# A change to a kernel

A Trainium2 kernel in raw Bass for eight cores. Each change is traced through the code before it is run; then its result is given, and at the end why.

## The inputs

From the reference program:

~~~python
D_MODEL = 1024
BATCH = 16
SEQ = 2048
DEPTH = 2
HEAD_DIM_A = 64
N_HEADS_A = 6
D_A = N_HEADS_A * HEAD_DIM_A
HEAD_DIM_B = 96
N_HEADS_B = 4
D_B = N_HEADS_B * HEAD_DIM_B
POOL_WINDOWS = (2, 4, 8, 16)
N_GROUPS_C = len(POOL_WINDOWS)
GROUP_DIM_C = 64
D_C = N_GROUPS_C * GROUP_DIM_C
D_MIX = D_A + D_B + D_C
D_IN = 2 * D_A + 2 * D_B + D_C
CONV_WIDTH = 31
CHUNK = 128
D_FF = ((8 * D_MODEL // 3 + 255) // 256) * 256
RMS_EPS = 1e-6
LN_EPS = 1e-5
kernel_name = "hybrid_conv_gmlp_pool_block"
def setup_inputs(seed: int = 0) -> dict:
    key = jax.random.key(seed)
    ks = jax.random.split(key, 20)
    n = lambda k, shape, s: jax.random.normal(k, shape, jnp.float32) * s
    L = DEPTH
    return {
        "x": n(ks[0], (BATCH, SEQ, D_MODEL), 1.0),
        "norm1_g": 1.0 + n(ks[1], (L, D_MODEL), 0.02),
        "w_in": n(ks[2], (L, D_MODEL, D_IN), D_MODEL ** -0.5),
        "conv_w": n(ks[3], (L, CONV_WIDTH, D_A), CONV_WIDTH ** -0.5),
        "conv_b": n(ks[4], (L, D_A), 0.01),
        "conv_ln_g": 1.0 + n(ks[5], (L, D_A), 0.02),
        "conv_ln_b": n(ks[6], (L, D_A), 0.01),
        "w_pw": n(ks[7], (L, D_A, D_A), D_A ** -0.5),
        "sg_ln_g": 1.0 + n(ks[8], (L, D_B), 0.02),
        "sg_ln_b": n(ks[9], (L, D_B), 0.01),
        "w_s": n(ks[10], (L, N_HEADS_B, CHUNK, CHUNK), CHUNK ** -0.5),
        "b_s": 1.0 + n(ks[11], (L, N_HEADS_B, CHUNK), 0.02),
        "w_pool": n(ks[12], (L, N_GROUPS_C, GROUP_DIM_C, GROUP_DIM_C), GROUP_DIM_C ** -0.5),
        "pool_scale": 1.0 + n(ks[13], (L, D_C), 0.02),
        "w_out": n(ks[14], (L, D_MIX, D_MODEL), D_MIX ** -0.5),
        "norm2_g": 1.0 + n(ks[15], (L, D_MODEL), 0.02),
        "w_gate_up": n(ks[16], (L, D_MODEL, 2 * D_FF), D_MODEL ** -0.5),
        "w_down": n(ks[17], (L, D_FF, D_MODEL), D_FF ** -0.5),
        "final_g": 1.0 + n(ks[18], (D_MODEL,), 0.02),
    }
~~~

## The kernel

This version passes the check below. Parts that the changes do not touch are left out, as marked.

~~~python
import numpy as np
import concourse.bass as bass
import concourse.mybir as mybir
from concourse.bass_utils import run_bass_kernel_spmd
F32 = mybir.dt.float32
BF16 = mybir.dt.bfloat16
AF = mybir.ActivationFunctionType
ALU = mybir.AluOpType
D = 1024
S = 2048
NT = 512
NJ = S // NT
NTC = S // 128
DA = 384
# ... lines 15 to 20 left out
CW = 31
ZH = 16
W = ZH + NT
NB = S // 32
NG = DA // 4
# ... lines 26 to 28 left out
CHUNKS = [(0, 6), (6, 6), (12, 6), (18, 4)]
LASTC = len(CHUNKS) - 1
# ... lines 31 to 40 left out
class Count:
    def __init__(self, nc, name, values, step=1):
        self.sem = nc.alloc_semaphore(name)
        self.step = step
        self.n = 0
        self.known = bool(values.get("complete"))
        self.values = values.setdefault(name, {})
    def up(self, *event):
        self.n += self.step
        self.values[event] = self.n
        return self.sem
    def at(self, *event):
        return self.values[event] if self.known else self.values.get(event, self.step)
# ... lines 54 to 70 left out
        return i, self.counts[name].sem, self.counts[name].at("bank", *prev)
# ... lines 72 to 76 left out
def build_pass(nseq, L, values):
    nc = bass.Bass("TRN2", target_bir_lowering=False)
    def din(name, shape):
        return nc.dram_tensor(name, list(shape), F32, kind="ExternalInput").ap()
    x_d = din("x", [nseq, S, D])
    norm1_g_d = din("norm1_g", [L, D])
    w_in_d = din("w_in", [L, D, DIN])
    conv_w_d = din("conv_w", [L, CW, DA])
# ... lines 85 to 91 left out
    b_s_d = din("b_s", [L, 4, 128])
    w_pool_d = din("w_pool", [L, 4, 64, 64])
    pool_scale_d = din("pool_scale", [L, DC])
    w_out_d = din("w_out", [L, D, D])
    norm2_g_d = din("norm2_g", [L, D])
    w_gu_d = din("w_gate_up", [L, D, 2 * DFF])
    w_down_d = din("w_down", [L, DFF, D])
    final_g_d = din("final_g", [D])
# ... lines 100 to 105 stand in the diff
        nbytes = int(np.prod(shape[1:])) * (4 if dt == F32 else 2)
        nbytes = (nbytes + 31) // 32 * 32
        c = cur if at is None else at
        off = c[0]
        c[0] += nbytes
        assert c[0] <= (top if at is None else at[1]), (name, c, top)
        return nc.alloc_sbuf_tensor_at(name, list(shape), dt, offset=off)
# ... lines 113 to 125 left out
    rsd = alloc("rsd", [128, 3, 16], F32)
# ... lines 127 to 134 left out
    rD = region(12288)
# ... lines 136 to 139 left out
    hT = alloc("hT", [128, NJ, 8, NT], BF16, rH())
# ... lines 141 to 145 left out
    cst[0] = alloc("c_lo", [128, 32, NG], F32, c)
# ... lines 147 to 149 left out
    w_out = alloc("w_out_sb", [128, 8, D], BF16, c)
    cA = [c[0], c[1]]
    yst = [alloc("yst%d" % i, [128, 4, DA], BF16, cA) for i in range(2)]
    ctk = [alloc("ct0", [128, 4, DA], F32, c), alloc("ct1", [128, 4, DA], F32, rC())]
# ... lines 154 to 159 stand in the diff
    ug = alloc("ug", [128, 3, NT], BF16, c)
    sg = [alloc("sg%d" % i, [128, DA], F32, rT(1536 * i)) for i in range(2)]
    junk = alloc("junk", [128, D], BF16, rD(1024))
# ... lines 163 to 174 left out
    hb_main = [alloc("hb%d" % i, [128, D], BF16, c) for i in range(4)]
# ... lines 176 to 183 left out
    hbB = alloc("hbB", [128, D], BF16, c)
# ... lines 185 to 198 left out
    pvst = [alloc("pvst%d" % i, [32, 128], F32, c) for i in range(L)]
    wlF = alloc("wlF", [128, L, NG], F32, c)
    bank = [nc.alloc_psum_tensor("bank%d" % i, [128, 512], F32) for i in range(8)]
    bankb = [b[:].bitcast(BF16) for b in bank]
    pe_ = Count(nc, "pe", values)
    dv_ = Count(nc, "dve", values)
    ac_ = Count(nc, "act", values)
    gp_ = Count(nc, "pool", values)
# ... lines 207 to 215 stand in the diff
    d_bs = Count(nc, "dma_bs", values, 16 * 6)
    d_cb = Count(nc, "dma_cb", values, 16 * 4)
    d_ws = Count(nc, "dma_ws", values, 16)
    d_gf = Count(nc, "dma_gf", values, 16)
    d_wag = Count(nc, "dma_wag", values, 16)
    d_wuvz = [Count(nc, "dma_wuvz%d" % i, values, 16) for i in range(3)]
# ... lines 222 to 232 stand in the diff
        if l > 0:
            return (s, l - 1)
        return (s - 1, L - 1) if s > 0 else None
    def next_of(s, l):
        if l + 1 < L:
# ... lines 238 to 251 stand in the diff
    def lead_of(s, l):
        return 4 if s == 0 and l == 0 else 10 if l > 0 else 5
    def late_fold(s, l):
        return s == 0 and l == 0
    def pvc(l, i):
        return pv[:, l, i:i + 1]
    def y_pieces(e, j, parts, sem):
        for b in parts:
            for c4 in range(4):
                i0 = 1 + 16 * j + b
                e.dma_start(out=pbuf[32 * c4:32 * c4 + 32, i0:i0 + 13:4, :],
                            in_=yst[j % 2][32 * b:32 * b + 32, :, c4 * NG:(c4 + 1) * NG]).then_inc(sem, 16)
# ... lines 264 to 271 stand in the diff
                (conv_ln_b_d[l], PV_LNB, 3), (pool_scale_d[l], PV_PS, 2), (sg_ln_g_d[l], PV_SGG, 3),
                (sg_ln_b_d[l], PV_SGB, 3)]
        for src, r0, nr in srcs:
            e.dma_start(out=pvst[l][r0:r0 + nr, :], in_=src.rearrange("(r c) -> r c", c=128)).then_inc(
                d_par[l].sem, 16)
    def tensor_engine(e):
        def group(*name):
            i, sem, v = BK.take(*name)
            if sem is not None:
# ... lines 281 to 287 left out
        def norm_tr(tag, tc):
            i = group("T", tag, tc)
            if hb_on_act(tag, tc):
                e.wait_ge(ac_.sem, ac_.at("hb", tag, tc))
            else:
                e.wait_ge(gp_.sem, gp_.at("hb", tag, tc))
            for k in range(8):
                ins = e.transpose(bankb[i][:, k * 128:(k + 1) * 128], hb_of(tag, tc)[:, k * 128:(k + 1) * 128], identb[:])
# ... lines 296 to 302 stand in the diff
                    e.wait_ge(d_wag.sem, d_wag.at(s, l))
                run(bank[i][:, 0:DA], [(hT[:, j, k, q * 128:(q + 1) * 128], w_ag[:, k, h * DA:(h + 1) * DA])
# ... lines 305 to 331 left out
        def fold_w(s, l):
            e.wait_ge(d_wo.sem, d_wo.at(s, l))
            e.wait_ge(ac_.sem, ac_.at("bank", "plT", s, l))
            for h in range(2):
# ... lines 336 to 340 left out
                for m in range(2):
                    i = group("wc", s, l, h, m)
                    run(bank[i][:], [(wplT[:, m, :], w_out[:, 6 + m, hc])]).then_inc(pe_.up("wc", s, l, h, m), 1)
        def spatial(s, l, j):
            e.wait_ge(ac_.sem, ac_.at("vn", s, l, j, 3))
# ... lines 346 to 352 left out
        def conv(s, l, n):
# ... lines 354 to 356 left out
            if n == 0:
                for j in range(NJ):
                    e.wait_ge(d_p[j].sem, d_p[j].at(s, l))
                e.wait_ge(d_ph.sem, d_ph.at(s, l))
# ... lines 361 to 401 left out
        def ya_tr(s, l, j):
            e.wait_ge(ac_.sem, ac_.at("cn", s, l, j, 3))
# ... lines 404 to 409 left out
        def out_proj(s, l, tc):
            j, q = tc // 4, tc % 4
            if q == 0:
# ... lines 413 to 419 stand in the diff
                    if n == 5 and q == 0 and h == 0:
                        e.wait_ge(ac_.sem, ac_.at("bank", "YA", s, l, j, 2))
                    ins = e.matmul(bank[i][:], hT[:, j, k, q * 128:(q + 1) * 128], w_out[:, k, h * 512:(h + 1) * 512],
                                   start=(n == 0), stop=(n == 7))
                ins.then_inc(pe_.up("wo", s, l, tc, h), 1)
        def gate_up(s, l, f, j):
            fp, half = f // 2, f % 2
            sl = fp % NRING
            fc = slice(half * 128, half * 128 + 128)
# ... lines 429 to 435 stand in the diff
                    pe_.up(nm, s, l, f, j), 1)
        def down(s, l, ci, tc):
            f0, nf = CHUNKS[ci]
            tok = slice(tc * 128, (tc + 1) * 128)
            if tc == 0:
                e.wait_ge(d_wd.sem, d_wd.at(s, l, ci))
            if tc % 4 == 0:
                e.wait_ge(dv_.sem, dv_.at("bank", "up", s, l, f0 + nf - 1, tc // 4))
# ... lines 444 to 465 left out
        for s, l in SL:
            t1 = (1, s, l)
            first = s == 0 and l == 0
            lead = lead_of(s, l)
            if first:
                for tc in range(4):
                    norm_tr(t1, tc)
# ... lines 473 to 475 left out
                for n in range(3, 7):
# ... lines 477 to 483 stand in the diff
                        taps(1, n)
                if first and tc == 6:
# ... lines 486 to 494 stand in the diff
            ya_tr(s, l, 0)
            spatial(s, l, NJ - 1)
            t2 = (2, s, l)
            for tc in range(NTC):
# ... lines 499 to 517 stand in the diff
                    for j in range(NJ):
                        for f in range(f0, f0 + nf):
                            gate_up(s, l, f, j)
# ... lines 521 to 527 stand in the diff
    def vector_engine(e):
        def norm_put(tag, tc):
            j, q = tc // 4, tc % 4
            if tag == (1, 0, 0) and tc == 8:
                e.wait_ge(d_ck.sem, d_ck.at("out"))
            g = pv[:, tag[2], (PV_G1 if tag[0] == 1 else PV_G2):][:, 0:8]
            e.wait_ge(pe_.sem, pe_.at("T", tag, tc))
            e.tensor_tensor(out=hT[:, j, :, q * 128:(q + 1) * 128],
# ... lines 536 to 541 stand in the diff
                if j >= 2:
                    e.wait_ge(d_p[j - 2].sem, d_p[j - 2].at(s, l))
                elif j == 0 and prev_of(s, l) is not None:
                    e.wait_ge(pe_.sem, pe_.at("dn", *prev_of(s, l), LASTC, NTC - 1, 1))
            e.wait_ge(ac_.sem, ac_.at("bank", "g", s, l, tc))
            e.wait_ge(pe_.sem, pe_.at("a", s, l, tc))
            e.tensor_tensor(out=yst[j % 2][:, q, :], in0=sg[tc % 2][:], in1=bank[BK("a", s, l, tc)][:, 0:DA],
                            op=ALU.mult).then_inc(BK.free("dve", "a", s, l, tc), 1)
        def ln_stats(buf, src, ready, done):
            for q in range(4):
                e.wait_ge(*ready(q))
                e.bn_stats(out=buf[:, q, 0:6], in_=src[:, q, :]).then_inc(dv_.up("bn", *done, q), 1)
# ... lines 554 to 559 left out
            e.tensor_scalar(out=buf[:, :, 9:10], in0=buf[:, :, 6:7], scalar1=-1.0, scalar2=None,
                            op0=ALU.mult).then_inc(dv_.up("st", *done), 1)
        def ln_v(s, l, j):
            if j > 0:
                e.wait_ge(ac_.sem, ac_.at("vn", s, l, j - 1, 3))
            elif prev_of(s, l) is not None:
                e.wait_ge(ac_.sem, ac_.at("vn", *prev_of(s, l), NJ - 1, 3))
            ln_stats(lnv, vg, lambda q: (ac_.sem, ac_.at("bank", "v", s, l, j, q)), ("lnv", s, l, j))
        def ln_a(s, l, j):
            e.wait_ge(d_ct[j].sem, d_ct[j].at(s, l))
            if j > 0:
                e.wait_ge(ac_.sem, ac_.at("cn", s, l, j - 1, 3))
            ln_stats(lna, ctk[j % 2], lambda q: (d_ct[j].sem, d_ct[j].at(s, l)), ("lna", s, l, j))
        def gate_b(s, l, j):
            for c in range(3):
                e.wait_ge(pe_.sem, pe_.at("s", s, l, j, c))
                out = hT[:, j, 3 + c, :].rearrange("p (q t) -> p q t", t=128)
                e.scalar_tensor_tensor(out=out, in0=bank[BK("s", s, l, j, c)][:].rearrange("p (q t) -> p q t", t=128),
                                       scalar=pvc(l, PV_SGG + c),
                                       in1=bT[:, c, :].unsqueeze(1).broadcast_to([128, 4, 128]),
                                       op0=ALU.mult, op1=ALU.add).then_inc(BK.free("dve", "s", s, l, j, c), 1)
            e.wait_ge(ac_.sem, ac_.at("bank", "u", s, l, j, 2))
            for c in range(3):
                e.wait_ge(dv_.sem, dv_.at("bank", "s", s, l, j, c))
                e.tensor_tensor(out=hT[:, j, 3 + c, :], in0=hT[:, j, 3 + c, :], in1=ug[:, c, :], op=ALU.mult).then_inc(
                    dv_.up("yb", s, l, j, c), 1)
        def conv_put(s, l, n):
# ... lines 587 to 593 left out
            src = bank[BK("cv", s, l, n)][:].rearrange("p (g b) -> p b g", b=NB)
# ... lines 595 to 603 left out
            e.wait_ge(ac_.sem, ac_.at("bank", "z", s, l, j, 1))
# ... lines 605 to 643 left out
            e.wait_ge(gp_.sem, gp_.at("rstd", tag, tc))
# ... lines 645 to 652 left out
        for i in range(2):
            e.wait_ge(d_wl[i].sem, d_wl[i].at())
        e.tensor_copy(out=wl4[:], in_=wlF[:]).then_inc(dv_.up("wl4"), 1)
        e.wait_ge(gp_.sem, gp_.at("identF"))
        e.wait_ge(gp_.sem, gp_.at("band0"))
        for c4 in range(4):
            ps = slice(32 * c4, 32 * c4 + 32)
            e.tensor_copy(out=band[ps, 33:65], in_=identF[ps, 32 * c4:32 * c4 + 32]).then_inc(dv_.up("band"), 1)
        def taps_put(l, n):
            w = min(5, 64 - 5 * n)
            e.wait_ge(pe_.sem, pe_.at("ck", l, n))
            e.tensor_copy(out=ck[l][:, 5 * n:5 * n + w, :].rearrange("p i g -> p (i g)"),
                          in_=bank[BK("ck", l, n)][:, 0:w * NG]).then_inc(BK.free("dve", "ck", l, n), 1)
# ... lines 666 to 680 left out
        e.wait_ge(dv_.sem, dv_.at("bank", "pv", 0))
# ... lines 682 to 688 left out
        for s, l in SL:
            t1 = (1, s, l)
            first = s == 0 and l == 0
            lead = lead_of(s, l)
            if first:
                for tc in range(4):
                    norm_put(t1, tc)
# ... lines 696 to 698 left out
            for tc in range(NTC):
# ... lines 700 to 706 stand in the diff
                        taps_put(1, n)
# ... lines 708 to 712 left out
            for j in range(NJ):
# ... lines 714 to 733 left out
                if j == NJ - 1:
                    ln_a(s, l, 1)
                pool_finals(s, l, j)
            gate_b(s, l, NJ - 1)
            t2 = (2, s, l)
            for tc in range(NTC):
                for h in range(2):
# ... lines 741 to 748 stand in the diff
                order = [(f, j) for f in range(f0, f0 + nf) for j in range(NJ)]
# ... lines 750 to 766 stand in the diff
                        if slot >= 4:
                            for h in range(2):
# ... lines 769 to 780 stand in the diff
                    for tc in range(NTC):
                        for h in range(2):
                            add_x(tc, h, "dn", s, l, ci, tc, h)
            if nx is None:
                final(s, 15)
    def scalar_engine(e):
        def square(tag, tc):
            kind = tag[0] % 3
            if tag[0] == 3:
                rest = hT[:, tc // 4, 2 * (tc % 4):2 * (tc % 4) + 2, :].rearrange("p k t -> p (k t)")
            elif edge(tag) and tc >= 7:
# ... lines 792 to 797 stand in the diff
                    e.wait_ge(pe_.sem, pe_.at("T", tag, hb_prev(tag, tc)))
# ... lines 799 to 805 stand in the diff
            if edge(tag) and tc >= 7:
                e.wait_ge(pe_.sem, pe_.at("T", tag, tc - 2))
            e.activation(out=hb_of(tag, tc)[:], in_=x[:, tc, :], func=AF.Copy,
                         scale=rsd[:, tag[0], tc:tc + 1]).then_inc(ac_.up("hb", tag, tc), 1)
# ... lines 810 to 815 stand in the diff
                e.wait_ge(dv_.sem, dv_.at("bank", "a", s, l, tc - 2))
            elif tc == 0:
                if prev_of(s, l) is not None:
                    e.wait_ge(pe_.sem, pe_.at("dn", *prev_of(s, l), LASTC, NTC - 1, 1))
# ... lines 820 to 835 left out
        def fold_w(s, l):
            for h in range(2):
                hc = slice(h * 512, (h + 1) * 512)
                e.wait_ge(pe_.sem, pe_.at("wa", s, l, h, 2))
                for ic in range(3):
                    e.activation(out=w_out[:, ic, hc], in_=bank[BK("wa", s, l, h, ic)][:], func=AF.Copy).then_inc(
                        BK.free("act", "wa", s, l, h, ic), 1)
                for m in range(2):
                    e.wait_ge(pe_.sem, pe_.at("wc", s, l, h, m))
                    e.activation(out=w_out[:, 6 + m, hc], in_=bank[BK("wc", s, l, h, m)][:], func=AF.Copy).then_inc(
                        BK.free("act", "wc", s, l, h, m), 1)
        def uvz(s, l, j):
            if j > 0:
                e.wait_ge(ac_.sem, ac_.at("vn", s, l, j - 1, 3))
# ... lines 850 to 857 left out
            if j > 0:
# ... lines 859 to 861 left out
                e.wait_ge(ac_.sem, ac_.at("zhalo", s, l, j))
# ... lines 863 to 877 left out
                e.wait_ge(dv_.sem, dv_.at("yb", s, l, j - 1, 2))
# ... lines 879 to 897 left out
        def expand(r):
            if r == 0:
                e.wait_ge(dv_.sem, dv_.at("stg0"))
                e.wait_ge(dv_.sem, dv_.at("bank", "ck", 0, 12))
# ... lines 902 to 905 left out
            e.activation(out=stg[r % 2][96:128, :, :, 96:128],
                         in_=ck[0][96:128, :, 24 * r:24 * r + 24].rearrange("p (s t) g -> p g s t", t=32),
                         func=AF.Copy).then_inc(ac_.up("xp", r), 1)
        def toe_write(r):
            e.wait_ge(dv_.sem, dv_.at("xp", r, 2))
            e.wait_ge(ac_.sem, ac_.at("xp", r))
# ... lines 912 to 914 left out
        def expand_later(n):
# ... lines 916 to 920 left out
            for c4 in range(4):
                ps = slice(32 * c4, 32 * c4 + 32)
                e.activation(out=stgC[n % 3][ps, :, :, 32 * c4:32 * c4 + 32],
                             in_=ckG[ps, :, 4 * n:4 * n + 4].rearrange("p (s t) g -> p g s t", t=32),
                             func=AF.Copy).then_inc(ac_.up("xp1", n, c4), 1)
        def taps_put(n):
            e.wait_ge(pe_.sem, pe_.at("ck", 1, n))
            e.activation(out=ck[1][:, 5 * n:5 * n + 5, :].rearrange("p i g -> p (i g)"),
                         in_=bank[BK("ck", 1, n)][:, 0:5 * NG], func=AF.Copy).then_inc(BK.free("act", "ck", 1, n), 1)
# ... lines 930 to 932 left out
        for s, l in SL:
            t1 = (1, s, l)
            first = s == 0 and l == 0
            if first:
# ... lines 937 to 941 left out
                hb_act(t1, 3)
# ... lines 943 to 946 left out
                sq_first(s, 5)
# ... lines 948 to 955 stand in the diff
                        sq_first(s, nt)
                        if hb_on_act(t1, nt):
                            hb_act(t1, nt)
# ... lines 959 to 963 left out
                if first and tc in (3, 6, 10, 13):
# ... lines 965 to 973 stand in the diff
            ya_put(s, l, 0)
            cn_apply(s, l, 1)
            t2 = (2, s, l)
            e.wait_ge(dv_.sem, dv_.at("yc", s, l, NJ - 1))
# ... lines 978 to 990 stand in the diff
            for ci, (f0, nf) in enumerate(CHUNKS):
                order = [(f, j) for f in range(f0, f0 + nf) for j in range(NJ)]
                if ci == LASTC:
                    order = [(f, j) for j in range(NJ) for f in range(f0, f0 + nf)]
                for f, j in order:
                    e.wait_ge(pe_.sem, pe_.at("gate", s, l, f, j))
                    if n >= 2:
                        e.wait_ge(dv_.sem, dv_.at("bank", "up", s, l, *hist[n - 2]))
                    hist.append((f, j))
# ... lines 1000 to 1021 stand in the diff
            e.wait_ge(ac_.sem, ac_.at("sq", tag, tc))
            e.tensor_scalar(out=rsd[:, kind, tc:tc + 1], in0=ssq[:, kind, tc:tc + 1], scalar1=RMS_EPS, scalar2=None,
                            op0=ALU.add).then_inc(gp_.up("ms", tag, tc), 1)
            e.wait_ge(gp_.sem, gp_.at("ms", tag, tc))
            e.tensor_tensor(out=rsd[:, kind, tc:tc + 1], in0=rsd[:, kind, tc:tc + 1], in1=mhalf[:, 0:1],
                            op=ALU.pow).then_inc(gp_.up("rstd", tag, tc), 1)
        def ln_scale(name, buf, s, l, j):
# ... lines 1029 to 1032 left out
            e.tensor_tensor(out=buf[:, :, 9:10], in0=buf[:, :, 9:10], in1=buf[:, :, 8:9],
                            op=ALU.mult).then_inc(gp_.up(name, s, l, j), 1)
        def hb_scale(tag, tc):
            rstd(tag, tc)
            if hb_on_act(tag, tc):
                return
            e.wait_ge(gp_.sem, gp_.at("rstd", tag, tc))
            if edge(tag) and tc >= 7:
                e.wait_ge(pe_.sem, pe_.at("T", tag, tc - 2))
            e.tensor_scalar(out=hb_of(tag, tc)[:], in0=x[:, tc, :], scalar1=rsd[:, tag[0], tc:tc + 1], scalar2=None,
                            op0=ALU.mult).then_inc(gp_.up("hb", tag, tc), 1)
# ... lines 1044 to 1052 left out
        def load_pw(s, l):
            e.memset(wpl[:], 0.0).then_inc(gp_.up("wpl0", s, l), 1)
            e.dma_start(out=wpw[:], in_=w_pw_d[l].rearrange("(k p) c -> p k c", p=128)).then_inc(d_wpw.up(s, l), 16)
            e.wait_ge(gp_.sem, gp_.at("wpl0", s, l))
            d_wpl.up(s, l)
            for g in range(4):
                m, h = g // 2, g % 2
                e.dma_start(out=wpl[64 * h:64 * h + 64, m, 64 * h:64 * h + 64], in_=w_pool_d[l, g]).then_inc(
                    d_wpl.sem, 16)
        def y_half(s, l):
            e.wait_ge(dv_.sem, dv_.at("bank", "a", s, l, NTC - 1))
            d_ph.up(s, l)
            y_pieces(e, NJ - 1, (2, 3), d_ph.sem)
        def load_wout(s, l):
            d_wo.up(s, l)
            for k0, k1 in ((0, 3), (6, 8), (3, 6)):
# ... lines 1069 to 1074 stand in the diff
            d_ring[sl].up(s, l, fp)
            for t in range(2):
                e.dma_start(out=ring[sl][:, t], in_=wv[:, :, t * DFF + 256 * fp:t * DFF + 256 * fp + 256]).then_inc(
                    d_ring[sl].sem, 16)
        def load_wd(s, l, ci):
            f0, nf = CHUNKS[ci]
            e.dma_start(out=wd[:, 0:nf, :],
                        in_=w_down_d[l, f0 * 128:(f0 + nf) * 128, :].rearrange("(f p) n -> p f n", p=128)).then_inc(
                d_wd.up(s, l, ci), 16)
# ... lines 1084 to 1086 left out
        e.wait_ge(gp_.sem, gp_.at("band0"))
        e.affine_select(out=identF[:], in_=onesF[:], pattern=[[-1, 128]], compare_op=ALU.is_equal, fill=0.0, base=0,
# ... lines 1089 to 1094 stand in the diff
        for m in range(2):
            e.iota(invc[:, m, :], [[1, ZH]], base=1, channel_multiplier=0,
                   allow_small_or_imprecise_dtypes=True).then_inc(gp_.up("iota"), 1)
        e.wait_ge(gp_.sem, gp_.at("mhalf"))
        for s, l in SL:
            t1 = (1, s, l)
            pr = prev_of(s, l)
            if pr is None:
                for tc in range(0, 4, 2):
                    rstd(t1, tc)
                    rstd(t1, tc + 1)
                    e.wait_ge(gp_.sem, gp_.at("rstd", t1, tc))
                    e.tensor_scalar(out=hb_of(t1, tc)[:], in0=x[:, tc, :], scalar1=rsd[:, 1, tc:tc + 1], scalar2=None,
                                    op0=ALU.mult).then_inc(gp_.up("hb", t1, tc), 1)
                load_ws(s, l)
                e.memset(pbuf[:, 0, :], 0.0).then_inc(gp_.up("pad", s, l), 1)
                for tc in range(4, 9):
                    hb_scale(t1, tc)
                load_win_uvz(s, l)
                for tc in range(9, NTC):
                    hb_scale(t1, tc)
            else:
# ... lines 1117 to 1123 stand in the diff
                    e.wait_ge(pe_.sem, pe_.at("T", t1, NTC - 1))
# ... lines 1125 to 1131 stand in the diff
                    e.wait_ge(d_out[i].sem, d_out[i].at(s - 1, NTC - 2 + i))
            e.memset(zc[:, :, 0:ZH], 0.0).then_inc(gp_.up("zhalo", s, l), 1)
            e.affine_select(out=wsT[:], in_=wsT[:], pattern=[[0, 4], [1, 128]], compare_op=ALU.is_ge, fill=0.0, base=0,
                            channel_multiplier=-1).then_inc(gp_.up("wsT", s, l), 1)
# ... lines 1136 to 1141 stand in the diff
                ln_scale("lnv", lnv, s, l, j)
# ... lines 1143 to 1159 stand in the diff
                e.wait_ge(d_ct[3].sem, d_ct[3].at(s, l))
                load_win_uvz(*nx)
                if l + 1 < L and s == 0:
                    e.wait_ge(ac_.sem, ac_.at("cn", s, l, NJ - 1, 3))
# ... lines 1164 to 1166 left out
                else:
                    load_win_ag(*nx)
            for ci, (f0, nf) in enumerate(CHUNKS):
                if ci < LASTC:
                    for fp in range(f0 // 2, (f0 + nf) // 2):
                        if fp + NRING < NFP:
# ... lines 1173 to 1193 stand in the diff
                e.wait_ge(d_tw[n // 6 % 2].sem, d_tw[n // 6 % 2].at(n // 6))
            if s == 0 and l > 0 and n == 0:
# ... lines 1196 to 1201 left out
        def y_move(s, l, j):
            e.wait_ge(dv_.sem, dv_.at("bank", "a", s, l, 4 * j + 3))
            d_p[j].up(s, l)
            y_pieces(e, j, (0, 1, 2, 3) if j < NJ - 1 else (0, 1), d_p[j].sem)
# ... lines 1206 to 1213 stand in the diff
            for b in range(4):
                for c4 in range(4):
                    i0 = 16 * (j % 2) + b
                    e.dma_start(out=ctk[j % 2][32 * b:32 * b + 32, :, c4 * NG:(c4 + 1) * NG],
                                in_=cst[j // 2][32 * c4:32 * c4 + 32, i0:i0 + 13:4, :]).then_inc(d_ct[j].sem, 16)
        def b_load(s, l):
            d_bs.up(s, l)
            for c, r0, n, h in BSROWS:
                e.dma_start(out=bT[r0:r0 + n, c, :], in_=b_s_d[l, h].partition_broadcast(n)).then_inc(d_bs.sem, 16)
            d_cb.up(s, l)
            for c4 in range(4):
                e.dma_start(out=cbT[32 * c4:32 * c4 + 32, :],
# ... lines 1226 to 1239 stand in the diff
                e.wait_ge(pe_.sem, pe_.at("dn", *pr, LASTC, NTC - 1, 1))
# ... lines 1241 to 1255 stand in the diff
                c_move(s, l, j)
            if l + 1 < L and s == 0:
# ... lines 1258 to 1260 left out
                for n in range(24):
                    e.wait_ge(ac_.sem, ac_.at("xp1", n, 3))
                    e.dma_start(out=toe_d[1, n], in_=stgC[n % 3][:].rearrange("p g s t -> p (g s t)")).then_inc(
                        d_tw1[n % 3].up(n), 16)
            if l + 1 == L:
                e.wait_ge(ac_.sem, ac_.at("cn", s, l, NJ - 1, 3))
                e.dma_start(out=gFB[:], in_=final_g_d.partition_broadcast(128)).then_inc(d_gf.up(s), 16)
                for tc in range(NTC):
                    e.wait_ge(dv_.sem, dv_.at("fin", s, tc))
# ... lines 1270 to 1276 stand in the diff
        block.tensor(tensor_engine)
# ... lines 1278 to 1283 left out
    values = {}
# ... lines 1285 to 1309 left out
~~~

## The check

Each version is built for the chip and then run in the instruction-level simulator with its race detector on. The run must end, and the outputs must be finite and agree with the reference within bounds. A version can fail by a data race, a semaphore race, a deadlock, NaN or inf, wrong values, a read of memory that it has not written, or a refusal by the build. The simulator fills memory that was never written with NaN and refuses most reads of bytes that still belong to an earlier tile.

## Change 1, to the kernel above

~~~diff
--- before.py
+++ after.py
@@ -100,6 +100,7 @@
     out_d = nc.dram_tensor("out", [nseq, S, D], F32, kind="ExternalOutput").ap()
     toe_d = nc.dram_tensor("toe_scratch", [L, 24, 128, 1024], BF16).ap()
     ck_d = nc.dram_tensor("ck_scratch", [L, 128, 64 * NG], BF16).ap()
+    wo_d = nc.dram_tensor("wo_scratch", [L, 128, 8 * D], BF16).ap()
     top = nc.sbuf_top
     cur = [(nc.sbuf_base + 31) // 32 * 32]
     def alloc(name, shape, dt, at=None):
@@ -154,6 +155,9 @@
     wsT = alloc("wsT", [128, 4, 128], BF16, c)
     cbT = alloc("cbT", [128, NG], F32, c)
     act = alloc("act", [128, 6, S], BF16, rA())
+    gB = alloc("gB", [128, D], F32, rD(8192))
+    c = rD()
+    hb_more = [alloc("hbm%d" % i, [128, D], BF16, c) for i in range(4)]
     c = rD()
     vg = alloc("vg", [128, 4, DB], F32, c)
     vn = alloc("vn", [128, 4, DB], BF16, c)
@@ -207,9 +211,10 @@
     counts = {"pe": pe_, "dve": dv_, "act": ac_, "pool": gp_}
     BK = Banks(values, counts)
     d_x = [Count(nc, "dma_x%d" % i, values, 16) for i in range(NTC)]
+    d_x0 = [Count(nc, "dma_x_first%d" % i, values, 16) for i in range(NTC)]
     d_out = [Count(nc, "dma_out%d" % i, values, 16) for i in range(2)]
     d_par = [Count(nc, "dma_par%d" % l, values, 16 * 7) for l in range(L)]
-    d_wl = [Count(nc, "dma_wl%d" % i, values, 16 * 2) for i in range(2)]
+    d_wl = [Count(nc, "dma_wl%d" % i, values, 16 * 4) for i in range(2)]
     d_tw = [Count(nc, "dma_toewr%d" % i, values, 16) for i in range(2)]
     d_tw1 = [Count(nc, "dma_toewr1_%d" % i, values, 16) for i in range(3)]
     d_ck = Count(nc, "dma_ck", values, 16)
@@ -222,11 +227,14 @@
     d_wpw = Count(nc, "dma_wpw", values, 16)
     d_wpl = Count(nc, "dma_wpl", values, 16 * 4)
     d_wo = Count(nc, "dma_wo", values, 16 * 3)
+    d_wf = [Count(nc, "dma_wfold%d" % i, values, 16) for i in range(2)]
     d_p = [Count(nc, "dma_p%d" % i, values, 16 * (16 if i < NJ - 1 else 8)) for i in range(NJ)]
     d_ph = Count(nc, "dma_p_half", values, 16 * 8)
     d_ct = [Count(nc, "dma_ct%d" % i, values, 16 * 16) for i in range(NJ)]
     d_toe = [Count(nc, "dma_toe%d" % i, values, 16) for i in range(NTOE)]
     d_ring = [Count(nc, "dma_ring%d" % i, values, 32) for i in range(NRING)]
+    d_g = Count(nc, "dma_g", values, 16)
+    d_h = [Count(nc, "dma_h%d" % i, values, 16) for i in range(4)]
     d_wd = Count(nc, "dma_wd", values, 16)
     SL = [(s, l) for s in range(nseq) for l in range(L)]
     def prev_of(s, l):
@@ -238,14 +246,20 @@
             return (s, l + 1)
         return (s + 1, 0) if s + 1 < nseq else None
     def hb_of(tag, tc):
+        if tag[0] == 2:
+            return (hb_main + hb_more)[tc % 8]
         return hb_edge[tc % 2] if edge(tag) else hb_main[tc % 4]
     def hb_prev(tag, tc):
         back = 2 if edge(tag) else 4
         return tc - back if tc >= back else None
     def edge(tag):
         return tag[0] == 1 and tag[2] == 0 and tag[1] > 0
+    def by_dma(tag):
+        return tag[0] == 2 or tag[0] == 1 and tag[2] > 0
+    def hb_ring(tag):
+        return 8 if tag[0] == 2 else 4
     def hb_on_act(tag, tc):
-        return tc % 2 == 1 if tag[0] == 1 else tc % 4 == 3
+        return tc % 2 == 1
     def conv_at(s, l, j, kind, i):
         table = CONV_AT_FIRST if s == 0 and l == 0 else CONV_AT
         return table.index((j, kind, i)) if (j, kind, i) in table else None
@@ -264,8 +278,12 @@
     def wl_load(e, i):
         d_wl[i].up()
         for c4 in (2 * i, 2 * i + 1):
-            e.dma_start(out=wlF[32 * c4:32 * c4 + CW, :, :],
-                        in_=conv_w_d[:, :, c4 * NG:(c4 + 1) * NG].rearrange("l k g -> k l g")).then_inc(d_wl[i].sem, 16)
+            for k0, k1 in ((0, 16), (16, CW)):
+                e.dma_start(out=wlF[32 * c4 + k0:32 * c4 + k1, :, :],
+                            in_=conv_w_d[:, k0:k1, c4 * NG:(c4 + 1) * NG].rearrange("l k g -> k l g")).then_inc(
+                    d_wl[i].sem, 16)
+    def x_load(e, s, tc):
+        e.dma_start(out=x[:, tc, :], in_=x_d[s, tc * 128:(tc + 1) * 128, :]).then_inc((d_x if s else d_x0)[tc].up(s), 16)
     def par_load(e, l):
         d_par[l].up()
         srcs = [(norm1_g_d[l], PV_G1, 8), (norm2_g_d[l], PV_G2, 8), (conv_ln_g_d[l], PV_LNG, 3),
@@ -296,7 +314,11 @@
             ins.then_inc(pe_.up("T", tag, tc), 1)
         def ag(s, l, tc):
             j, q = tc // 4, tc % 4
-            e.wait_ge(dv_.sem, dv_.at("bank", "T", (1, s, l), tc))
+            if not by_dma((1, s, l)):
+                e.wait_ge(dv_.sem, dv_.at("bank", "T", (1, s, l), tc))
+            elif q == 0:
+                for i in range(4):
+                    e.wait_ge(d_h[i].sem, d_h[i].at((1, s, l), j))
             for h, nm in enumerate(("a", "g")):
                 i = group(nm, s, l, tc)
                 if tc == 0 and h == 0:
@@ -413,7 +435,10 @@
                 e.wait_ge(dv_.sem, dv_.at("yb", s, l, j, 2))
                 e.wait_ge(dv_.sem, dv_.at("yc", s, l, j))
                 if j == 0:
-                    e.wait_ge(ac_.sem, ac_.at("bank", "wc", s, l, 1, 1))
+                    if s == 0:
+                        e.wait_ge(ac_.sem, ac_.at("bank", "wc", s, l, 1, 1))
+                    else:
+                        e.wait_ge(d_wf[1].sem, d_wf[1].at(s, l))
             for h in range(2):
                 i = group("wo", s, l, tc, h)
                 for n, k in enumerate((3, 4, 5, 6, 7, 0, 1, 2)):
@@ -429,7 +454,8 @@
             if j == 0 and half == 0:
                 e.wait_ge(d_ring[sl].sem, d_ring[sl].at(s, l, fp))
             if f == 0:
-                e.wait_ge(dv_.sem, dv_.at("bank", "T", (2, s, l), 4 * j + 3))
+                for q in range(4):
+                    e.wait_ge(d_h[q].sem, d_h[q].at((2, s, l), j))
             for t, nm in enumerate(("gate", "up")):
                 i = group(nm, s, l, f, j)
                 run(bank[i][:], [(ring[sl][:, t, k, fc], hT[:, j, k, :]) for k in range(8)]).then_inc(
@@ -477,7 +503,7 @@
                     taps(1, n)
             for tc in range(NTC):
                 ag(s, l, tc)
-                if tc + lead < NTC:
+                if tc + lead < NTC and not by_dma(t1):
                     norm_tr(t1, tc + lead)
                 if first and tc < 2:
                     for n in range(7 + 3 * tc, 10 + 3 * tc):
@@ -486,9 +512,9 @@
                     pv_tr(1)
                 if tc == 14:
                     prep_s(s, l)
-                    if not late_fold(s, l):
+                    if s == 0 and not late_fold(s, l):
                         prep_w(s, l)
-            if not late_fold(s, l):
+            if s == 0 and not late_fold(s, l):
                 fold_w(s, l)
             for j in range(NJ):
                 uvz(s, l, j)
@@ -499,19 +525,12 @@
                 out_proj(s, l, tc)
                 if tc % 4 == 2 and tc + 2 < NTC:
                     ya_tr(s, l, tc // 4 + 1)
-                if tc >= 3:
-                    norm_tr(t2, tc - 3)
             nx = next_of(s, l)
             for ci, (f0, nf) in enumerate(CHUNKS):
                 if ci < LASTC:
                     for f in range(f0, f0 + nf):
                         for j in range(NJ):
                             gate_up(s, l, f, j)
-                            if f == 0 and j == 0:
-                                norm_tr(t2, 13)
-                            if f == 0 and j == 1:
-                                norm_tr(t2, 14)
-                                norm_tr(t2, 15)
                     for tc in range(NTC):
                         down(s, l, ci, tc)
                 else:
@@ -521,7 +540,7 @@
                             slot = 4 * j + f - f0
                             if slot >= 4:
                                 down(s, l, ci, slot - 4)
-                            if nx is not None and slot >= 16 - lead_of(*nx):
+                            if nx is not None and nx[1] == 0 and slot >= 16 - lead_of(*nx):
                                 norm_tr((1,) + nx, slot - 16 + lead_of(*nx))
                     for q in range(4):
                         down(s, l, ci, 12 + q)
@@ -536,6 +555,15 @@
                             in0=bankb[BK("T", tag, tc)].rearrange("p (k t) -> p k t", t=128),
                             in1=g.unsqueeze(2).broadcast_to([128, 8, 128]), op=ALU.mult).then_inc(
                 BK.free("dve", "T", tag, tc), 1)
+        def hb_g(tag, tc):
+            if tc == 0:
+                e.wait_ge(d_g.sem, d_g.at(tag))
+            n = hb_ring(tag)
+            if tc >= n:
+                e.wait_ge(d_h[tc % 4].sem, d_h[tc % 4].at(tag, (tc - n) // 4))
+            e.wait_ge(gp_.sem, gp_.at("rstd", tag, tc))
+            e.scalar_tensor_tensor(out=hb_of(tag, tc)[:], in0=x[:, tc, :], scalar=rsd[:, tag[0], tc:tc + 1], in1=gB[:],
+                                   op0=ALU.mult, op1=ALU.mult).then_inc(dv_.up("hb", tag, tc), 1)
         def glu(s, l, tc):
             j, q = tc // 4, tc % 4
             if q == 0:
@@ -700,7 +728,9 @@
                 glu(s, l, tc)
                 if l == 0 and s > 0 and tc < 4:
                     final(s - 1, 12 + tc)
-                if tc + lead < NTC:
+                if by_dma(t1) and tc < 2:
+                    hb_g(t1, 14 + tc)
+                if tc + lead < NTC and not by_dma(t1):
                     norm_put(t1, tc + lead)
                 if first and tc < 2:
                     for n in ((8,), (10, 12))[tc]:
@@ -741,8 +771,10 @@
                     add_x(tc, h, "wo", s, l, tc, h)
                 if tc in (2, 6):
                     ln_a(s, l, tc // 4 + 2)
-                if tc >= 3:
-                    norm_put(t2, tc - 3)
+                if tc >= 2:
+                    hb_g(t2, tc - 2)
+            hb_g(t2, 14)
+            hb_g(t2, 15)
             nx = next_of(s, l)
             n = 0
             for ci, (f0, nf) in enumerate(CHUNKS):
@@ -750,17 +782,14 @@
                 if ci == LASTC:
                     order = [(f, j) for j in range(NJ) for f in range(f0, f0 + nf)]
                 for f, j in order:
+                    if s == 0 and f == 0 and j == 0:
+                        e.wait_ge(d_wf[0].sem, d_wf[0].at(s, l))
                     e.wait_ge(ac_.sem, ac_.at("bank", "gate", s, l, f, j))
                     e.wait_ge(pe_.sem, pe_.at("up", s, l, f, j))
                     e.tensor_tensor(out=act[:, f - f0, j * NT:(j + 1) * NT], in0=tt_[n % 2][:],
                                     in1=bank[BK("up", s, l, f, j)][:], op=ALU.mult).then_inc(
                         BK.free("dve", "up", s, l, f, j), 1)
                     n += 1
-                    if f == 0 and j == 0:
-                        norm_put(t2, 13)
-                    if f == 0 and j == 1:
-                        norm_put(t2, 14)
-                        norm_put(t2, 15)
                     if ci == LASTC:
                         fi = f - f0
                         slot = 4 * j + fi
@@ -769,12 +798,16 @@
                                 add_x(slot - 4, h, "dn", s, l, ci, slot - 4, h)
                         if l + 1 == L and slot >= 5:
                             final(s, slot - 5)
-                        if nx is not None and slot >= 16 - lead_of(*nx):
+                        if l + 1 < L and slot >= 6:
+                            hb_g((1,) + nx, slot - 6)
+                        if nx is not None and nx[1] == 0 and slot >= 16 - lead_of(*nx):
                             norm_put((1,) + nx, slot - 16 + lead_of(*nx))
                 if ci == LASTC:
                     for tc in range(12, NTC):
                         for h in range(2):
                             add_x(tc, h, "dn", s, l, ci, tc, h)
+                        if l + 1 < L:
+                            hb_g((1,) + nx, tc - 2)
                         if l + 1 == L and (tc == 12 or nx is None):
                             final(s, tc - 1)
                 if ci < LASTC:
@@ -792,6 +825,14 @@
                 rest = junk[:]
                 if tc > 7:
                     e.wait_ge(ac_.sem, ac_.at("sq", tag, tc - 1))
+            elif tag[0] == 2:
+                rest = hb_of(tag, tc)[:]
+                if tc >= 8:
+                    e.wait_ge(d_h[tc % 4].sem, d_h[tc % 4].at(tag, tc // 4 - 2))
+            elif by_dma(tag):
+                rest = hbB[:]
+                if tc > 0:
+                    e.wait_ge(ac_.sem, ac_.at("sq", tag, tc - 1))
             else:
                 rest = hb_of(tag, tc)[:]
                 if hb_prev(tag, tc) is not None:
@@ -799,7 +840,7 @@
             e.activation(out=rest, in_=x[:, tc, :], func=AF.Square, scale=1.0 / 32.0,
                          accum_out=ssq[:, kind, tc:tc + 1]).then_inc(ac_.up("sq", tag, tc), 1)
         def sq_first(s, tc):
-            e.wait_ge(d_x[tc].sem, d_x[tc].at(s))
+            e.wait_ge((d_x if s else d_x0)[tc].sem, (d_x if s else d_x0)[tc].at(s))
             square((1, s, 0), tc)
         def hb_act(tag, tc):
             e.wait_ge(gp_.sem, gp_.at("rstd", tag, tc))
@@ -810,6 +851,11 @@
         def last_square(s, l, tc):
             e.wait_ge(dv_.sem, dv_.at("bank", "dn", s, l, LASTC, tc, 1))
             square((1, s, l + 1) if l + 1 < L else (3, s, 0), tc)
+        def h_move(tag, tc):
+            j, q = tc // 4, tc % 4
+            e.wait_ge(dv_.sem, dv_.at("hb", tag, tc))
+            e.dma_start(out=hT[:, j, :, q * 128:(q + 1) * 128], in_=hb_of(tag, tc)[:], transpose=True).then_inc(
+                d_h[q].up(tag, j), 16)
         def sig(s, l, tc):
             e.wait_ge(pe_.sem, pe_.at("g", s, l, tc))
             if tc >= 2:
@@ -948,8 +994,8 @@
                 hb_act(t1, 5)
             for tc in range(NTC):
                 sig(s, l, tc)
-                if l > 0 and tc == 0:
-                    hb_act(t1, 15)
+                if by_dma(t1) and tc < 3:
+                    h_move(t1, 13 + tc)
                 if l == 0:
                     nt = tc + (6 if first else 7)
                     if nt < NTC:
@@ -965,9 +1011,9 @@
                     toe_write((3, 6, 10, 13).index(tc))
                 if tc == 14:
                     prep_s(s, l)
-                    if not late_fold(s, l):
+                    if s == 0 and not late_fold(s, l):
                         prep_w(s, l)
-            if not late_fold(s, l):
+            if s == 0 and not late_fold(s, l):
                 fold_w(s, l)
             for j in range(NJ):
                 uvz(s, l, j)
@@ -978,13 +1024,14 @@
             for tc in range(NTC):
                 e.wait_ge(dv_.sem, dv_.at("bank", "wo", s, l, tc, 1))
                 square(t2, tc)
-                if tc > 0 and hb_on_act(t2, tc - 1):
-                    hb_act(t2, tc - 1)
+                if tc >= 3:
+                    h_move(t2, tc - 3)
                 if tc in (4, 8):
                     cn_apply(s, l, tc // 4 + 1)
                 if tc % 4 == 2 and tc + 2 < NTC:
                     ya_put(s, l, tc // 4 + 1)
-            hb_act(t2, 15)
+            for tc in range(13, NTC - 1):
+                h_move(t2, tc)
             nx = next_of(s, l)
             n = 0
             hist = []
@@ -1000,22 +1047,24 @@
                     e.activation(out=tt_[n % 2][:], in_=bank[BK("gate", s, l, f, j)][:], func=AF.Silu).then_inc(
                         BK.free("act", "gate", s, l, f, j), 1)
                     n += 1
+                    if n == 1:
+                        h_move(t2, NTC - 1)
                     if l + 1 < L and s == 0 and 4 <= n - 1 < 28:
                         expand_later(n - 5)
                     if ci == LASTC:
                         slot = 4 * j + f - f0
                         if slot >= 4:
                             last_square(s, l, slot - 4)
-                        if l + 1 < L and slot >= 5 and hb_on_act((1,) + nx, slot - 5):
-                            hb_act((1,) + nx, slot - 5)
+                        if l + 1 < L and slot >= 7:
+                            h_move((1,) + nx, slot - 7)
                         if l + 1 == L and nx is not None and slot >= 9:
                             sq_first(s + 1, slot - 9)
                             if hb_on_act((1,) + nx, slot - 9):
                                 hb_act((1,) + nx, slot - 9)
             for tc in range(12, NTC):
                 last_square(s, l, tc)
-                if l + 1 < L and tc < 15 and hb_on_act((1,) + nx, tc - 1):
-                    hb_act((1,) + nx, tc - 1)
+                if l + 1 < L:
+                    h_move((1,) + nx, tc - 3)
     def gpsimd_engine(e):
         def rstd(tag, tc):
             kind = tag[0] % 3
@@ -1069,6 +1118,9 @@
                 e.dma_start(out=w_out[:, k0:k1, :],
                             in_=w_out_d[l, k0 * 128:k1 * 128, :].rearrange("(k p) n -> p k n", p=128)).then_inc(
                     d_wo.sem, 16)
+        def load_g(tag):
+            src = norm1_g_d if tag[0] == 1 else norm2_g_d
+            e.dma_start(out=gB[:], in_=src[tag[2]].partition_broadcast(128)).then_inc(d_g.up(tag), 16)
         def load_ring(s, l, fp):
             sl = fp % NRING
             wv = w_gu_d[l].rearrange("(k p) c -> p k c", p=128)
@@ -1089,6 +1141,8 @@
                         channel_multiplier=1).then_inc(gp_.up("identF"), 1)
         e.wait_ge(gp_.sem, gp_.at("identF"))
         e.tensor_copy(out=identb[:], in_=identF[:]).then_inc(gp_.up("identb"), 1)
+        for tc in range(4, NTC):
+            x_load(e, 0, tc)
         e.memset(stg[1][:].rearrange("p g s t -> p (g s t)").bitcast(F32), 0.0).then_inc(gp_.up("stg1"), 1)
         e.memset(mhalf[:], -0.5).then_inc(gp_.up("mhalf"), 1)
         e.memset(onesb[:], 1.0).then_inc(gp_.up("onesb"), 1)
@@ -1117,7 +1171,11 @@
                 e.wait_ge(pe_.sem, pe_.at("dn", *pr, LASTC, NTC - 1, 1))
                 e.memset(pbuf[:, 0, :], 0.0).then_inc(gp_.up("pad", s, l), 1)
                 load_ws(s, l)
-                load_wout(s, l)
+                if s == 0:
+                    load_wout(s, l)
+                else:
+                    e.wait_ge(d_wf[0].sem, d_wf[0].at(0, l))
+                    e.dma_start(out=w_out[:].rearrange("p k n -> p (k n)"), in_=wo_d[l]).then_inc(d_wf[1].up(s, l), 16)
                 if l == 0:
                     for tc in range(7, NTC):
                         hb_scale(t1, tc)
@@ -1125,7 +1183,8 @@
                 elif s == 0:
                     for i in range(3):
                         e.wait_ge(d_tw1[i].sem, d_tw1[i].at(21 + i))
-                load_pw(s, l)
+                if s == 0:
+                    load_pw(s, l)
             e.wait_ge(ac_.sem, ac_.at("bank", "ws", s, l))
             if l == 0 and s > 0:
                 for i in range(2):
@@ -1136,6 +1195,8 @@
             y_half(s, l)
             if pr is None:
                 e.wait_ge(ac_.sem, ac_.at("xp", 3))
+                e.wait_ge(d_p[NJ - 1].sem, d_p[NJ - 1].at(s, l))
+                e.wait_ge(d_ph.sem, d_ph.at(s, l))
                 load_pw(s, l)
                 load_wout(s, l)
             for j in range(3):
@@ -1143,17 +1204,20 @@
             ln_scale("lna", lna, s, l, 0)
             ln_scale("lnv", lnv, s, l, 3)
             ln_scale("lna", lna, s, l, 1)
+            e.wait_ge(dv_.sem, dv_.at("yb", s, l, NJ - 1, 2))
+            t2 = (2, s, l)
+            load_g(t2)
             e.wait_ge(d_ct[0].sem, d_ct[0].at(s, l))
             e.wait_ge(d_ct[1].sem, d_ct[1].at(s, l))
             for fp in range(NRING):
                 load_ring(s, l, fp)
-            e.wait_ge(dv_.sem, dv_.at("yb", s, l, NJ - 1, 2))
-            load_wd(s, l, 0)
-            t2 = (2, s, l)
             for tc in range(NTC):
-                hb_scale(t2, tc)
+                rstd(t2, tc)
                 if tc in (2, 6):
                     ln_scale("lna", lna, s, l, tc // 4 + 2)
+            for q in range(4):
+                e.wait_ge(d_h[q].sem, d_h[q].at(t2, NJ - 1))
+            load_wd(s, l, 0)
             nx = next_of(s, l)
             if nx is not None:
                 e.wait_ge(d_ct[2].sem, d_ct[2].at(s, l))
@@ -1173,21 +1237,21 @@
                             e.wait_ge(pe_.sem, pe_.at("up", s, l, 2 * fp + 1, NJ - 1))
                             load_ring(s, l, fp + NRING)
                     e.wait_ge(pe_.sem, pe_.at("dn", s, l, ci, NTC - 1, 1))
+                    if ci + 1 == LASTC and l + 1 < L:
+                        load_g((1,) + nx)
                     load_wd(s, l, ci + 1)
                     if ci == 0 and l + 1 < L and s == 0:
                         e.wait_ge(ac_.sem, ac_.at("xp1", 23, 3))
                         load_win_ag(*nx)
             if l + 1 < L:
                 for tc in range(NTC):
-                    hb_scale((1,) + nx, tc)
+                    rstd((1,) + nx, tc)
             else:
                 for slot in range(4, 20):
                     rstd((3, s, 0), slot - 4)
                     if nx is not None and 9 <= slot < 16:
                         hb_scale((1,) + nx, slot - 9)
     def sync_engine(e):
-        def x_load(s, tc):
-            e.dma_start(out=x[:, tc, :], in_=x_d[s, tc * 128:(tc + 1) * 128, :]).then_inc(d_x[tc].up(s), 16)
         def toe_load(s, l, n):
             sl = n % NTOE
             if s == 0 and l == 0 and n % 6 == 0:
@@ -1206,8 +1270,9 @@
         def c_move(s, l, j):
             if j == 0:
                 e.wait_ge(dv_.sem, dv_.at("bank", "cv", s, l, NCV - 1))
-            if j == 1:
+            if j == 1 and s == 0:
                 e.wait_ge(ac_.sem, ac_.at("bank", "wc", s, l, 1, 1))
+                e.dma_start(out=wo_d[l], in_=w_out[:].rearrange("p k n -> p (k n)")).then_inc(d_wf[0].up(s, l), 16)
             if j >= 2:
                 e.wait_ge(ac_.sem, ac_.at("cn", s, l, j - 2, 3))
             d_ct[j].up(s, l)
@@ -1226,14 +1291,13 @@
                             in_=conv_b_d[l, c4 * NG:(c4 + 1) * NG].partition_broadcast(32)).then_inc(d_cb.sem, 16)
         e.wait_ge(dv_.sem, dv_.at("wl0"))
         wl_load(e, 0)
-        for tc in range(12):
-            x_load(0, tc)
+        for tc in range(4):
+            x_load(e, 0, tc)
+        par_load(e, 1)
+        b_load(0, 0)
         e.wait_ge(dv_.sem, dv_.at("bank", "ck", 1, 12))
         e.wait_ge(ac_.sem, ac_.at("bank", "ck", 1, 11))
         e.dma_start(out=ck_d[1], in_=ck[1][:].rearrange("p i g -> p (i g)")).then_inc(d_ck.up("out"), 16)
-        for tc in range(12, NTC):
-            x_load(0, tc)
-        par_load(e, 1)
         for s, l in SL:
             pr = prev_of(s, l)
             if pr is not None:
@@ -1241,15 +1305,16 @@
                 b_load(s, l)
             y_move(s, l, 0)
             y_move(s, l, 1)
-            if pr is None:
-                b_load(s, l)
             y_move(s, l, 2)
             if l == 0 and s > 0:
                 e.wait_ge(pe_.sem, pe_.at("T", (1, s, l), NTC - 1))
             e.wait_ge(dv_.sem, dv_.at("bank", "a", s, l, NTC - 1))
+            if pr is None:
+                y_move(s, l, 3)
             for n in range(NTOE):
                 toe_load(s, l, n)
-            y_move(s, l, 3)
+            if pr is not None:
+                y_move(s, l, 3)
             for n in range(NTOE, 24):
                 toe_load(s, l, n)
             for j in range(NJ):
@@ -1270,7 +1335,7 @@
                     e.dma_start(out=out_d[s, tc * 128:(tc + 1) * 128, :], in_=ost[tc % 2][:]).then_inc(
                         d_out[tc % 2].up(s, tc), 16)
                     if s + 1 < nseq:
-                        x_load(s + 1, tc)
+                        x_load(e, s + 1, tc)
         for i in range(2):
             e.wait_ge(d_out[i].sem, d_out[i].at(nseq - 1, NTC - 2 + i))
     with nc.Block() as block:
~~~

### Trace

1. The hunks, in diff order.
   - DRAM `wo_d` is added.
   - `gB` (4096 bytes) goes at `rD(8192)`, and `hb_more` (four bf16 rows of 2048 bytes) at `rD()`.
   - New counters are `d_x0`, `d_wf` (2), `d_g` and `d_h` (4). The `d_wl` step becomes 64.
   - `hb_of` for tag 2 becomes an 8-slot ring. `by_dma` and `hb_ring` are new, and `hb_on_act` changes.
   - `wl_load` splits its rows, and `x_load` is shared by two engines.
   - On PE, `ag` and `gate_up` wait on `d_h`, the transposes of by_dma tags go, and the fold runs only for s == 0.
   - On Vector, `hb_g` replaces `norm_put` for by_dma tags, and a `d_wf[0]` wait is added.
   - On Scalar, the `square` targets change, `h_move` (a DMA transpose) replaces `hb_act` for by_dma tags, and the fold is for s == 0 only.
   - On GpSimd, the diff adds `load_g` and the x loads, reloads the folded weights for s > 0, moves `load_wd` of chunk 0, and calls `rstd` alone in place of `hb_scale`.
   - On Sync, the diff adds the store to `wo_d` and moves `par_load`, `b_load` and `y_move(3)`.

2. Space: does the overlay fit? `hb_more` is 4 × 2048 = 8192 bytes, and `gB` is 8192 to 12288, which exactly ends `region(12288)`. `vg` is 4·384·4 = 6144 bytes and `vn` is 3072, if DB is 384. These share the region in time only. It fits.

3. Does `load_g(t2)` overwrite live `vn` or `ug`? GpSimd first waits `dv_.at("yb", s, l, NJ - 1, 2)`. That multiply reads `ug`, and Vector had waited for PE `s` of j = 3, which follows the spatial reads. The overlay write is ordered.

4. Is `load_wd(s, l, 0)` ordered against the new buffers? The allocation line of `wd` is left out. Its six 2048-byte rows make 12288 bytes, so it may share rD. The new loop waits `d_h[q].at(t2, NJ - 1)` for all q before the load. For the last chunk nf = 4, so only bytes 0 to 8191 of `wd` are written. A `gB` loaded just before would survive. Closed under either placement.

5. `h_move` operands: the source is bf16 [128, 1024] in SBUF, the destination is hT as [128, 8, 128] in SBUF, and the issuer is Scalar. The Trainium skill's DMA page allows a transpose from SP or ACT, 2-byte, into SBUF, with partitions a multiple of 16. All printed transposing DMAs are on the Scalar queue, so two transposing streams do not arise from printed lines. Whether the builder accepts the three-dimensional destination is not shown.

6. hT overwrites at t2: `h_move(t2, tc-3)` runs after Scalar waited `("bank", "wo", s, l, tc, 1)`, so both halves of out_proj for that block have been read. At the next layer, slot 7 (j = 1) moves tc 0 into j = 0. The wait for gate at j = 1 puts all j = 0 gate and up matmuls behind it. Slot 15 moves tc 8 into j = 2 while j = 3 runs. Closed.

7. Deadlock at the layer seam: Vector's `hb_g` covers 0 to 9 in slots 6 to 15, 10 to 13 in the tail, and 14 and 15 after glu 0 and 1. Scalar moves 0 to 8 in slots 7 to 15, 9 to 12 in the tail, and 13 to 15 after sig 0 to 2. `hb_g(13)` needs move 9, issued in Scalar's tail at 12, which needs only Vector's add_x of 12. `hb_g(15)` needs move 11, already issued. PE needs j = 3 only at ag 12. No cycle.

8. t2 progress: `hb_g(t2, tc-2)` needs square tc−2, which needs add_x tc−2. Move 15 waits for the first gate (`n == 1`), which needs only `d_h` for j = 0 and the ring weights. `load_wd` waits for move 15 but does not block that gate. No cycle.

9. The fold: `wo_d[l]` is written at c_move j = 1 after `wc` 1,1. For s > 0 GpSimd waits `d_wf[0].at(0, l)` before reading it, and PE waits `d_wf[1].at(s, l)` before out_proj. Before the s = 0 reload of `w_out` for the next layer, Vector's `d_wf[0]` wait feeds `up`, then `dn`, which GpSimd awaits. Every read has its writer.

10. `d_wl`: two values of c4 times two pieces is 4 DMAs, or 64 = 16 × 4. The counts agree. `d_x0` keeps the first-sequence loads apart from Sync's later ones, and `sq_first` selects the same counter.

11. `d_h` for tag 1 of l > 0: can two moves be in flight on one counter? The ring is 4, so `hb_g(4)` waits `d_h[0].at(tag, 0)`, that is move 0, before it fills the buffer that move 4 sends. Move 4 waits `dv_.at("hb", tag, 4)`. Only one increment per counter is outstanding at any time. Closed.

12. `d_h` for tag 2: the ring is 8, but `h_move` still uses `d_h[q]` with q = tc % 4. Let base be the value of `d_h[0]` before t2.
    - Move 0 is issued in Scalar's pass tc = 3 and would bring base+16.
    - `hb_g(4)` has `if tc >= n` with n = 8, so it does not wait on `d_h`.
    - Square 4 writes slot 4 (`hb_more[0]`), and its `tc >= 8` wait does not apply.
    - Move 4 is issued in pass tc = 7, after `hb(4)` only.
    - In pass tc = 8, square waits `d_h[0].at(tag, 8 // 4 - 2)` = base+16, and `hb_g(8)` waits the same value.

13. Does anything finish move 0 before move 4 is issued? PE's `d_h` waits for t2 are in gate_up f = 0, after all of out_proj. GpSimd's are after rstd 15. Vector's and Scalar's first are at tc = 8. Between passes 3 and 7, Scalar waits on `wo`, `hb`, `cn` and `ya` events, and the printed ones do not depend on a `d_h` completion. Moves 0 and 4 can therefore both be in flight on `d_h[0]`.

14. Could the common Scalar queue order the two completions? The Trainium skill's DMA page says completion is not FIFO per issuing engine. It warns that, with two DMAs in flight on one semaphore, a wait for the first can be filled by the second's early engine completions, and it asks for one semaphore per in-flight slot. The wait for base+16 can therefore be met by increments of move 4 while move 0 is unfinished.

15. The pattern recurs: move 8 follows the ambiguous base+16 wait while move 4 may be open, and square 12 then waits base+32. The same holds for q = 1 to 3 and every (s, l). The consequence is that square 8 and `hb_g(8)` may overwrite slot 0 while move 0 still reads it, and that gate_up j = 0 may read hT early. The printed counters respect the rule elsewhere: `d_p[j]`, `d_ct[j]`, `d_x[tc]` and the ring counters are each held one group at a time.

16. Remaining place: `square` for by_dma tag 1 writes `hbB`, whose region neighbours are left out, so nothing can be decided there. Consecutive squares are ordered by `ac_.at("sq", tag, tc - 1)`.

17. Weighing: the sequencing of buffers, fold and seam holds. The one fault found is the four `d_h` counters serving an eight-slot ring, first met at t2 tc = 8 of the first layer. There a wait can be met by either of two unordered increments. The possible overwrite of a row still being moved follows from the same wait. The forecast is a semaphore race. The doubt is whether the detector takes same-queue DMAs as ordered.

Verdict before the run: it fails with a semaphore race (chance of passing: 32 in 100).

### Result

The version failed with a semaphore race.

~~~text
SemaphoreRace: Activation (I-21273) waits for semaphore $177 dma_h0 >= 16, which can be met by Activation (I-21243) (incremented it to 16) and also by Activation (I-21271) (incremented it to 32): on hardware the wait may pass after either.
~~~

## Trying a fix

Steps 12 to 14 already found this fault. On dma_h0, Activation I-21273, the square at tc = 8, waits for 16. Move 0 (I-21243) or move 4 (I-21271) can meet that wait. One repair is one counter per slot of the eight-slot ring, with the waits for t2 re-indexed.

~~~diff
--- before.py
+++ after.py
@@ -235,5 +235,5 @@
     d_ring = [Count(nc, "dma_ring%d" % i, values, 32) for i in range(NRING)]
     d_g = Count(nc, "dma_g", values, 16)
-    d_h = [Count(nc, "dma_h%d" % i, values, 16) for i in range(4)]
+    d_h = [Count(nc, "dma_h%d" % i, values, 16) for i in range(8)]
     d_wd = Count(nc, "dma_wd", values, 16)
     SL = [(s, l) for s in range(nseq) for l in range(L)]
@@ -456,5 +456,6 @@
             if f == 0:
                 for q in range(4):
-                    e.wait_ge(d_h[q].sem, d_h[q].at((2, s, l), j))
+                    hc = d_h[(4 * j + q) % 8]
+                    e.wait_ge(hc.sem, hc.at((2, s, l), j))
             for t, nm in enumerate(("gate", "up")):
                 i = group(nm, s, l, f, j)
@@ -561,5 +562,5 @@
             n = hb_ring(tag)
             if tc >= n:
-                e.wait_ge(d_h[tc % 4].sem, d_h[tc % 4].at(tag, (tc - n) // 4))
+                e.wait_ge(d_h[tc % n].sem, d_h[tc % n].at(tag, (tc - n) // 4))
             e.wait_ge(gp_.sem, gp_.at("rstd", tag, tc))
             e.scalar_tensor_tensor(out=hb_of(tag, tc)[:], in0=x[:, tc, :], scalar=rsd[:, tag[0], tc:tc + 1], in1=gB[:],
@@ -829,5 +830,5 @@
                 rest = hb_of(tag, tc)[:]
                 if tc >= 8:
-                    e.wait_ge(d_h[tc % 4].sem, d_h[tc % 4].at(tag, tc // 4 - 2))
+                    e.wait_ge(d_h[tc % 8].sem, d_h[tc % 8].at(tag, tc // 4 - 2))
             elif by_dma(tag):
                 rest = hbB[:]
@@ -856,5 +857,5 @@
             e.wait_ge(dv_.sem, dv_.at("hb", tag, tc))
             e.dma_start(out=hT[:, j, :, q * 128:(q + 1) * 128], in_=hb_of(tag, tc)[:], transpose=True).then_inc(
-                d_h[q].up(tag, j), 16)
+                d_h[tc % hb_ring(tag)].up(tag, j), 16)
         def sig(s, l, tc):
             e.wait_ge(pe_.sem, pe_.at("g", s, l, tc))
@@ -1216,6 +1217,6 @@
                 if tc in (2, 6):
                     ln_scale("lna", lna, s, l, tc // 4 + 2)
-            for q in range(4):
-                e.wait_ge(d_h[q].sem, d_h[q].at(t2, NJ - 1))
+            for i in range(8):
+                e.wait_ge(d_h[i].sem, d_h[i].at(t2, 2 + i // 4))
             load_wd(s, l, 0)
             nx = next_of(s, l)
~~~

Move 8 on counter 0 now follows the wait for move 0, and move 12 on counter 4 follows the wait for move 4; the other slots match. GpSimd waits for moves 8 to 15 before `load_wd`. Tag 1 keeps four counters with its four-slot ring. Four more semaphores are needed, dma_h0 being $177. The chief risk is a second fault that the race hid, such as the neighbours of `hbB` or the moved loads of the first layer. Chance of passing: 77 in 100.

The patched version passed the check.

The passed check confirms that eight counters cure the fault in the detector's model; the patched version was not run on a chip. The waits still name the moves that free each slot, so the eight-slot ring and the overlap of moves 0 and 4 stay. The patch gives up four more semaphores and adds no order beyond the need. One counter per slot was not the only possible repair: a wait for move 0 before move 4 is issued, and likewise for the later pairs, would also separate the counts, but it would give up that overlap. GpSimd's widened wait was not tested alone. No other printed place calls for the same mend.

## Why change 1 failed

The rule is the one on the Trainium skill's DMA page: DMAs that may be in flight together need separate semaphores unless every wait counts all of them, because each DMA's engines post separate increments and a wait for the first alone can be filled by the second. Before the change, PE transposes read these rows and the waits named `pe_.at("T", ...)`, a count that one engine raises in program order.

By the skill page a chip is exposed too: square 8 may overwrite a row still being moved, or `gate_up` may read hT early. Not run on hardware.

The trace in hindsight. Steps 12 to 14 decided it: the two moves, passes 3, 7 and 8, and the value 16 all fit the message.

Step 8, "needs only `d_h` for j = 0 and the ring weights", is false: `gate_up` also calls `group(nm, s, l, f, j)`, which through `BK.take` likely gets the count at which the bank's prior holder has freed it. No deadlock follows, since the patched version passes with the same call.

Step 16 rested on left-out lines. The result settles the doubt about same-queue DMAs for this wait: the detector does not take the increments of moves 0 and 4 on `dma_h0` as ordered. Fold, seam and overlay pass in the patched version.

To carry over. When a buffer ring is deepened, compare its depth with the number of DMA semaphores: a counter indexed modulo 4 under an eight-slot ring lets two DMAs be in flight on one semaphore unless another wait separates them.
